# Reordering of PE and DVE work: held Q-projection units, the layer-0 conv gate inside the output projection, and the layer-1 row norm inside the first conv product

A Trainium2 kernel in Tile, reviewed for correctness before it was run.

## The reference

~~~python
import jax, jax.numpy as jnp
from jax import lax
import numpy as np
D_MODEL = 2048
BATCH = 1
SEQ = 128
DEPTH = 2
DEC_BATCH = 1
DEC_SEQ = 256
PAST_LEN = 128
GRID_W = 64
HEAD_DIM = 128
N_Q_HEADS = 8
N_KV_HEADS = 2
Q_PER_KV = N_Q_HEADS // N_KV_HEADS
ATT_WIDTH = N_Q_HEADS * HEAD_DIM
KV_WIDTH = N_KV_HEADS * HEAD_DIM
CONV_WIDTH = D_MODEL - ATT_WIDTH
CONF_WIDTH = 31
SHORT_WIDTH = 3
WINDOW = 128
Q_BLOCK = 128
ROPE_THETA = 10000.0
EPS = 1e-6
NEG_INF = -1e30
IN0 = 3 * CONV_WIDTH + 2 * ATT_WIDTH + 2 * KV_WIDTH
IN1 = 4 * CONV_WIDTH + 2 * ATT_WIDTH + 2 * KV_WIDTH
kernel_name = "hybrid_dit_prefix_context_step"
def _split(x, sizes):
    idx, acc = [], 0
    for s in sizes[:-1]:
        acc += s
        idx.append(acc)
    return jnp.split(x, idx, axis=-1)
def rms_norm(x, g):
    xf = x.astype(jnp.float32)
    y = xf * lax.rsqrt(jnp.mean(xf * xf, axis=-1, keepdims=True) + EPS)
    return (y * g.astype(jnp.float32)).astype(x.dtype)
def layer_norm(x, g, b):
    xf = x.astype(jnp.float32)
    mu = jnp.mean(xf, axis=-1, keepdims=True)
    var = jnp.mean(jnp.square(xf - mu), axis=-1, keepdims=True)
    y = (xf - mu) * lax.rsqrt(var + EPS)
    return (y * g.astype(jnp.float32) + b.astype(jnp.float32)).astype(x.dtype)
def adaln(cond, w_mod, b_mod):
    m = jax.nn.silu(cond) @ w_mod + b_mod
    shift, scale, gate = jnp.split(m, 3, axis=-1)
    return shift[:, None, :], scale[:, None, :], gate[:, None, :]
def depthwise_conv(x, w):
    k = w.shape[0]
    return lax.conv_general_dilated(
        x, w[:, None, :].astype(x.dtype), window_strides=(1,),
        padding=[(k // 2, k // 2)], dimension_numbers=("NWC", "WIO", "NWC"),
        feature_group_count=x.shape[-1])
def rope_tables(n_tokens):
    rows = n_tokens // GRID_W
    r = jnp.repeat(jnp.arange(rows), GRID_W).astype(jnp.float32)
    col = jnp.tile(jnp.arange(GRID_W), rows).astype(jnp.float32)
    half = HEAD_DIM // 2
    inv = ROPE_THETA ** (-jnp.arange(0, half, 2, dtype=jnp.float32) / half)
    ang_r = r[:, None] * inv
    ang_c = col[:, None] * inv
    ang = jnp.concatenate([ang_r, ang_r, ang_c, ang_c], axis=-1)
    return jnp.cos(ang)[None, :, None, :], jnp.sin(ang)[None, :, None, :]
def _rot_half(u):
    u1, u2 = jnp.split(u, 2, axis=-1)
    return jnp.concatenate([-u2, u1], axis=-1)
def apply_rope(x, cos, sin):
    xr, xc = jnp.split(x, 2, axis=-1)
    xrot = jnp.concatenate([_rot_half(xr), _rot_half(xc)], axis=-1)
    return (x.astype(jnp.float32) * cos + xrot.astype(jnp.float32) * sin).astype(x.dtype)
def attend(q, k, v, bias, sink):
    s = jnp.einsum("bqhgd,bkhd->bhgqk", q, k).astype(jnp.float32) * (HEAD_DIM ** -0.5)
    if bias is not None:
        s = s + bias
    if sink is None:
        p = jax.nn.softmax(s, axis=-1)
    else:
        sk = sink.astype(jnp.float32).reshape(N_KV_HEADS, Q_PER_KV)[None, :, :, None, None]
        sk = jnp.broadcast_to(sk, s.shape[:-1] + (1,))
        p = jax.nn.softmax(jnp.concatenate([s, sk], axis=-1), axis=-1)[..., :-1]
    return jnp.einsum("bhgqk,bkhd->bqhgd", p.astype(v.dtype), v)
def dense_attention(q, k, v, sink):
    bn, s, h, hd = q.shape
    nb = s // Q_BLOCK
    qb = q.reshape(bn, nb, Q_BLOCK, N_KV_HEADS, Q_PER_KV, hd).swapaxes(0, 1)
    out = lax.map(lambda qi: attend(qi, k, v, None, sink), qb)
    return out.swapaxes(0, 1).reshape(bn, s, h * hd)
def window_attention(q, k, v, k_ctx, v_ctx, sink):
    bn, s, h, hd = q.shape
    nb = s // Q_BLOCK
    span = Q_BLOCK + 2 * WINDOW
    n_ctx = k_ctx.shape[1]
    pad = ((0, 0), (WINDOW, WINDOW), (0, 0), (0, 0))
    kp = jnp.pad(k, pad)
    vp = jnp.pad(v, pad)
    qb = q.reshape(bn, nb, Q_BLOCK, N_KV_HEADS, Q_PER_KV, hd).swapaxes(0, 1)
    ctx_bias = jnp.zeros((Q_BLOCK, n_ctx), jnp.float32)
    def block(args):
        qi, bi = args
        start = bi * Q_BLOCK
        kb = lax.dynamic_slice_in_dim(kp, start, span, axis=1)
        vb = lax.dynamic_slice_in_dim(vp, start, span, axis=1)
        qpos = start + jnp.arange(Q_BLOCK)
        kpos = start - WINDOW + jnp.arange(span)
        valid = ((kpos[None, :] >= 0) & (kpos[None, :] < s)
                 & (jnp.abs(qpos[:, None] - kpos[None, :]) <= WINDOW))
        bias = jnp.concatenate(
            [ctx_bias, jnp.where(valid, 0.0, NEG_INF).astype(jnp.float32)], axis=-1)
        return attend(qi, jnp.concatenate([k_ctx, kb], axis=1),
                      jnp.concatenate([v_ctx, vb], axis=1), bias, sink)
    out = lax.map(block, (qb, jnp.arange(nb)))
    return out.swapaxes(0, 1).reshape(bn, s, h * hd)
def mixer_even(h, w_in, conv_w, conv_b, ln_g, ln_b, qn_g, kn_g, w_out, rope, ctx_kv):
    bn, s, _ = h.shape
    proj = h @ w_in
    ga, gb, gate_a, q, k, v, gate_b = _split(
        proj, [CONV_WIDTH, CONV_WIDTH, CONV_WIDTH, ATT_WIDTH, KV_WIDTH, KV_WIDTH, ATT_WIDTH])
    a = ga * jax.nn.sigmoid(gb)
    a = depthwise_conv(a, conv_w) + conv_b
    a = jax.nn.silu(layer_norm(a, ln_g, ln_b)) * jax.nn.silu(gate_a)
    q = rms_norm(q.reshape(bn, s, N_Q_HEADS, HEAD_DIM), qn_g)
    k = rms_norm(k.reshape(bn, s, N_KV_HEADS, HEAD_DIM), kn_g)
    v = v.reshape(bn, s, N_KV_HEADS, HEAD_DIM)
    if ctx_kv is None:
        k_all, v_all = k, v
    else:
        q = apply_rope(q, *rope)
        k = apply_rope(k, *rope)
        k_all = jnp.concatenate([ctx_kv[0], k], axis=1)
        v_all = jnp.concatenate([ctx_kv[1], v], axis=1)
    b = dense_attention(q, k_all, v_all, None) * jax.nn.silu(gate_b)
    return jnp.concatenate([a, b], axis=-1) @ w_out, k, v
def mixer_odd(h, w_in, sink, short_w, w_out, rope, ctx_kv):
    bn, s, _ = h.shape
    proj = h @ w_in
    q, k, v, gate_c, db, dc, dx, gate_d = _split(
        proj, [ATT_WIDTH, KV_WIDTH, KV_WIDTH, ATT_WIDTH,
               CONV_WIDTH, CONV_WIDTH, CONV_WIDTH, CONV_WIDTH])
    q = q.reshape(bn, s, N_Q_HEADS, HEAD_DIM)
    k = k.reshape(bn, s, N_KV_HEADS, HEAD_DIM)
    v = v.reshape(bn, s, N_KV_HEADS, HEAD_DIM)
    if ctx_kv is None:
        c_out = dense_attention(q, k, v, sink)
    else:
        q = apply_rope(q, *rope)
        kr = apply_rope(k, *rope)
        c_out = window_attention(q, kr, v, ctx_kv[0], ctx_kv[1], sink)
    c_out = c_out * jax.nn.silu(gate_c)
    d_out = db * depthwise_conv(dc * dx, short_w) * jax.nn.silu(gate_d)
    return jnp.concatenate([c_out, d_out], axis=-1) @ w_out, k, v
def setup_inputs(seed: int = 0) -> dict:
    key = jax.random.key(seed)
    ks = iter(jax.random.split(key, 40))
    f32 = jnp.float32
    def nrm(shape, scale):
        return jax.random.normal(next(ks), shape, f32) * scale
    def gain(n):
        return 1.0 + nrm((n,), 0.02)
    d = D_MODEL
    kv_shape = (DEC_BATCH, PAST_LEN, N_KV_HEADS, HEAD_DIM)
    return {
        "x_prompt": nrm((BATCH, SEQ, d), 1.0),
        "x_sample": nrm((DEC_BATCH, DEC_SEQ, d), 1.0),
        "cache_k0": nrm(kv_shape, 1.0),
        "cache_v0": nrm(kv_shape, 1.0),
        "cache_k1": nrm(kv_shape, 1.0),
        "cache_v1": nrm(kv_shape, 1.0),
        "c": nrm((DEC_BATCH, d), 1.0),
        "c_ctx": nrm((d,), 1.0),
        "mod_w0": nrm((d, 3 * d), 0.5 * d ** -0.5),
        "mod_b0": nrm((3 * d,), 0.01),
        "norm_g0": gain(d),
        "w_in0": nrm((d, IN0), d ** -0.5),
        "conv_w0": nrm((CONF_WIDTH, CONV_WIDTH), CONF_WIDTH ** -0.5),
        "conv_b0": nrm((CONV_WIDTH,), 0.01),
        "ln_g0": gain(CONV_WIDTH),
        "ln_b0": nrm((CONV_WIDTH,), 0.01),
        "q_norm_g0": gain(HEAD_DIM),
        "k_norm_g0": gain(HEAD_DIM),
        "w_out0": nrm((d, d), d ** -0.5),
        "mod_w1": nrm((d, 3 * d), 0.5 * d ** -0.5),
        "mod_b1": nrm((3 * d,), 0.01),
        "norm_g1": gain(d),
        "w_in1": nrm((d, IN1), d ** -0.5),
        "sink1": nrm((N_Q_HEADS,), 0.5),
        "short_w1": nrm((SHORT_WIDTH, CONV_WIDTH), SHORT_WIDTH ** -0.5),
        "w_out1": nrm((d, d), d ** -0.5),
        "final_norm_g": gain(d),
    }
def reference(x_prompt, x_sample, cache_k0, cache_v0, cache_k1, cache_v1, c, c_ctx,
              mod_w0, mod_b0, norm_g0, w_in0, conv_w0, conv_b0, ln_g0, ln_b0,
              q_norm_g0, k_norm_g0, w_out0,
              mod_w1, mod_b1, norm_g1, w_in1, sink1, short_w1, w_out1, final_norm_g):
    rope = rope_tables(x_sample.shape[1])
    caches = [(cache_k0, cache_v0), (cache_k1, cache_v1)]
    mods = [(mod_w0, mod_b0, norm_g0), (mod_w1, mod_b1, norm_g1)]
    cond_ctx = c_ctx[None, :]
    xp, xs = x_prompt, x_sample
    new_kv = []
    for layer in range(DEPTH):
        w_mod, b_mod, g = mods[layer]
        sh, sc, gt = adaln(cond_ctx, w_mod, b_mod)
        hp = rms_norm(xp, g) * (1.0 + sc) + sh
        sh2, sc2, gt2 = adaln(c, w_mod, b_mod)
        hs = rms_norm(xs, g) * (1.0 + sc2) + sh2
        if layer % 2 == 0:
            op, kc, vc = mixer_even(hp, w_in0, conv_w0, conv_b0, ln_g0, ln_b0,
                                    q_norm_g0, k_norm_g0, w_out0, rope, None)
            os_, _, _ = mixer_even(hs, w_in0, conv_w0, conv_b0, ln_g0, ln_b0,
                                   q_norm_g0, k_norm_g0, w_out0, rope, caches[layer])
        else:
            op, kc, vc = mixer_odd(hp, w_in1, sink1, short_w1, w_out1, rope, None)
            os_, _, _ = mixer_odd(hs, w_in1, sink1, short_w1, w_out1, rope, caches[layer])
        new_kv.append((kc, vc))
        xp = xp + gt * op
        xs = xs + gt2 * os_
    y_prompt = rms_norm(xp, final_norm_g)
    y_sample = rms_norm(xs, final_norm_g)
    return (y_prompt, y_sample, new_kv[0][0], new_kv[0][1], new_kv[1][0], new_kv[1][1])
_drawn_inputs = setup_inputs
def setup_inputs(seed=0):
    import zlib
    import numpy as np
    out = dict(_drawn_inputs(seed))
    spreads = {}
    factors = {'cache_k0': 8.0,
     'cache_v0': 8.0,
     'cache_k1': 8.0,
     'cache_v1': 6.589,
     'mod_b0': 4.294,
     'norm_g0': 2.989,
     'conv_b0': 8.0,
     'ln_g0': 8.0,
     'ln_b0': 26.677,
     'q_norm_g0': 8.0,
     'k_norm_g0': 2.889,
     'mod_b1': 4.314,
     'norm_g1': 2.85,
     'sink1': 64.0,
     'final_norm_g': 8.547}
    for name, (base, spread) in spreads.items():
        noise = np.random.default_rng([zlib.crc32(name.encode()), seed]).standard_normal(out[name].shape)
        drawn = base * np.exp(spread * noise) if base else spread * noise
        out[name] = __import__('jax').numpy.asarray(drawn.astype(out[name].dtype))
    for name, factor in factors.items():
        out[name] = (out[name] * factor).astype(out[name].dtype)
    return out
~~~

## The kernel before

This version passed the check below.

Parts that the change does not touch are left out, as marked.

~~~python
from contextlib import ExitStack, contextmanager
import numpy as np
import concourse.bass as bass
import concourse.bacc as bacc
import concourse.tile as tile
from concourse import mybir
from concourse._compat import with_exitstack
from concourse.bass_utils import run_bass_kernel_spmd
F32 = mybir.dt.float32
F32R = mybir.dt.float32r
AF = mybir.ActivationFunctionType
ALU = mybir.AluOpType
AX = mybir.AxisListType
PSUM = bass.MemoryType.PSUM
SYNC = mybir.DependencyInfo(mybir.DependencyClass.Sync, mybir.DependencyReason.DATA)
NOSYNC = mybir.DependencyInfo(mybir.DependencyClass.NoSync, mybir.DependencyReason.DATA)
P = 128
D = 2048
KC = D // P
T = 384
TS = T + 2
NT = 3
SEQ = 128
DEC = 256
HD = 128
NH = 8
NKV = 2
CW = 1024
CONF = 31
HALF = CONF // 2
PADW = HALF + SEQ + HALF + DEC + HALF
CVW = PADW - 2 * HALF
S0 = SEQ + HALF
EPS = 1e-6
LATER = 4000
NRAW = 6
NHI = 3
NLO = 3
FILL = 3
R0 = 1.7
SCALE_AT = (9, 11)
RA = 0.9
RB = 0.8
GRID_W = 64
GROUPS = ((0, 0, SEQ), (1, SEQ, T))
@with_exitstack
def trunk(ctx: ExitStack, tc: tile.TileContext, d: dict, o: dict):
    nc = tc.nc
    const = ctx.enter_context(tc.tile_pool(name="const", bufs=1))
    big = ctx.enter_context(tc.tile_pool(name="big", bufs=1))
    wp = ctx.enter_context(tc.tile_pool(name="wp", bufs=NRAW))
    tmp = ctx.enter_context(tc.tile_pool(name="tmp", bufs=2))
    small = ctx.enter_context(tc.tile_pool(name="small", bufs=2))
    ps_acc = ctx.enter_context(tc.tile_pool(name="ps_acc", bufs=5, space=PSUM))
    ps_aux = ctx.enter_context(tc.tile_pool(name="ps_aux", bufs=2, space=PSUM))
    ps_gv = ctx.enter_context(tc.tile_pool(name="ps_gv", bufs=1, space=PSUM))
    def aux(name):
        return ps_aux.tile([P, 512], F32, tag="aux", name=name)
    def acc(name):
        return ps_acc.tile([P, 512], F32, tag="acc", name=name)
    ident = const.tile([P, P], F32, name="ident")
    nc.sync.dma_start(ident, d["ident"])
    vecs = const.tile([P, NV], F32, name="vecs")
    nc.scalar.dma_start(vecs, d["vecs"])
# ... lines 65 to 69 left out
    ones = const.tile([P, 1], F32, name="ones")
    nc.vector.memset(ones, 1.0)
    mhalf = const.tile([P, 1], F32, name="mhalf")
    nc.vector.memset(mhalf, -0.5)
    cst = const.tile([P, 2 * KC + 30], F32, name="cst")
    nc.vector.memset(cst, 0.0)
    for g, name in enumerate(("c_ctx", "c")):
        nc.scalar.activation(cst[:, g:2 * KC:2], vec(name), AF.Silu)
    def side_load(dst, src):
        ins = nc.gpsimd.dma_start(dst, src).ins
        if order["hold"] is not None:
            tc.add_manual_dep(ins, order["hold"].name, SYNC, reason="side loads wait")
    order = {"last": None, "split": None, "hold": None, "must": None, "halves": 0}
    def sync_load(dst, src):
        ins = nc.sync.dma_start(dst, src).ins
        if order["last"] is not None:
            tc.add_manual_dep(ins, order["last"].name, NOSYNC, reason="load order")
        order["last"] = ins
    def load_w(w, k0, nk, f0, nf, raw=None):
        if raw is None:
            raw = wp.tile([P, nk, nf], F32, tag="raw", name="raw")
        sync_load(raw, w[:, k0:k0 + nk, f0:f0 + nf])
        return raw
    base = tc.cur_priority
    mods = {}
    ring = {"slots": [], "n": 0}
    def ring_slot():
        if not ring["slots"]:
            return None
        ring["n"] += 1
        return ring["slots"][ring["n"] % len(ring["slots"])]
    def gemv_block(w, f0, nf, stat, done):
        nk = 2048 // nf
        st = {}
        def unit(u):
            if u == 0:
                st["ps"] = ps_gv.tile([P, 512], F32, tag="gv", name="gv")
            ps = st["ps"]
            slot = ring_slot()
            if slot is not None:
                raws = [load_w(w, nk * u, nk, f0, nf, slot.rearrange("p (k f) -> p k f", f=nf))]
            else:
                raws = [load_w(w, nk * u + nk // 2 * i, nk // 2, f0, nf) for i in range(2)]
            for i in range(nk):
                g = i % 4
                k = nk * u + i
                raw = raws[i * len(raws) // nk]
                nc.tensor.matmul(ps[32 * g:32 * g + 32, :nf], lhsT=stat(k), rhs=raw[:, i % raw.shape[1], :],
                                 start=(k < 4), stop=(k >= KC - 4))
            if nk * (u + 1) == KC:
                gs = tmp.tile([P, 512], F32, tag="gs", name="gs", bufs=1)
                nc.scalar.copy(gs[:, :nf], ps[:, :nf])
                done(gs, ps)
        return [lambda u=u: unit(u) for u in range(KC // nk)]
    def mod_tile(layer, part):
        m = const.tile([P, KC, 2], F32, name=f"mod{layer}{part}")
        mods[layer, part] = m
        return m
    def mod_finish(layer, part, sl, parts):
# ... lines 129 to 131 left out
        dst = mods[layer, part][:, sl, :]
        if parts is not None:
            nc.vector.tensor_reduce(dst, parts, AX.X, ALU.add)
        bb = b[:, sl].unsqueeze(2).broadcast_to([P, n, 2])
        nc.vector.tensor_tensor(dst, dst, bb, ALU.add)
        if part == 1:
            gg = gn[:, sl].unsqueeze(2).broadcast_to([P, n, 2])
            nc.vector.scalar_tensor_tensor(dst, dst, 1.0, gg, ALU.add, ALU.mult)
    def mod_part(layer, part, widths=(512, 512, 512, 512), f0=0):
        if (layer, part) not in mods:
            mod_tile(layer, part)
        def consume(f0, nf, gs, pc):
            n = nf // P
            for i in range(n):
                nc.tensor.transpose(pc[:, i * P:(i + 1) * P], gs[:, i * P:(i + 1) * P], ident)
            sl = slice(f0 // P, (f0 + nf) // P)
            mod_finish(layer, part, sl, pc[:, :nf].rearrange("p (k g r) -> p k r g", g=4, r=32)[:, :, 0:2, :])
        units = []
        for nf in widths:
            units += gemv_block(d[f"mod_w{layer}"][4 * part + f0 // 512], f0 % 512, nf, lambda k: cst[:, 2 * k:2 * k + 32],
                                lambda gs, ps, f0=f0, nf=nf: consume(f0, nf, gs, ps))
            f0 += nf
        return units
    crow = const.tile([P, 2, D], F32, name="crow")
    def load_crow():
# ... lines 157 to 161 left out
    def mod_rows(layer, part, j, slots, behind=None):
        if (layer, part) not in mods:
            mod_tile(layer, part)
        *slots, junk = slots
        n = junk.shape[1]
        sm = const.tile([P, 4, 2, D // n], F32, name=f"sm{layer}{part}{j}")
        with later(LATER):
            for i in range(4):
                for h in range(D // n):
                    raw = slots[turn["n"] % len(slots)]
                    turn["n"] += 1
                    side_load(raw, d[f"modT{layer}"][16 * part + 4 * j + i, :, h * n:(h + 1) * n])
                    for g in range(2):
                        ins = nc.vector.tensor_tensor_reduce(out=raw if g else junk, in0=raw, in1=crow[:, g, h * n:(h + 1) * n],
                                                             scale=1.0, scalar=0.0, op0=ALU.mult, op1=ALU.add,
                                                             accum_out=sm[:, i, g, h:h + 1]).ins
                        if behind is not None:
                            tc.add_manual_dep(ins, behind.name, NOSYNC, reason="not before its place")
        def done():
            sl = slice(4 * j, 4 * j + 4)
            if n == D:
                nc.vector.tensor_copy(mods[layer, part][:, sl, :], sm[:, :, :, 0])
            mod_finish(layer, part, sl, None if n == D else sm)
        return done
    def pow_half(dst):
        nc.gpsimd.tensor_tensor(dst, dst, mhalf.broadcast_to([P, dst.shape[1]]), ALU.pow)
    def rsqrt(x):
        y = small.tile(list(x.shape), F32, tag="ny", name="ny")
        t = small.tile(list(x.shape), F32, tag="nt", name="nt")
# ... lines 191 to 193 left out
        for n in range(3):
            nc.vector.tensor_tensor(t, y, y, ALU.mult)
            nc.vector.scalar_tensor_tensor(t, t, -0.5, x, ALU.mult, ALU.mult)
            nc.vector.scalar_tensor_tensor(x if n == 2 else y, t, 1.5, y, ALU.add, ALU.mult)
    def rstd_cols(parts, mean, name, behind=None):
        ps = aux(name)
        for n, av in enumerate(parts):
            for t in range(NT):
                order["sum"] = nc.tensor.matmul(ps[:, t:t + 1], lhsT=av[:, t * P:(t + 1) * P], rhs=ones,
                                                start=(n == 0 and t == 0),
                                                stop=(n == len(parts) - 1 and t == NT - 1)).ins
                if behind is not None:
                    tc.add_manual_dep(order["sum"], behind.name, NOSYNC, reason="not before its place")
        rs = const.tile([P, NT], F32, name=name)
        nc.vector.tensor_scalar(rs, ps[:, :NT], 1.0 / mean, EPS, ALU.mult, ALU.add)
        (pow_half if behind is None else rsqrt)(rs)
        return rs
    def by_token(rs, name):
        pb = aux(name)
        dgs = tmp.tile([P, T], F32, tag="wk", name="diag", bufs=4)
        for t in range(NT):
            dg = dgs[:, t * P:(t + 1) * P]
            nc.vector.tensor_scalar(dg, ident, rs[:, t:t + 1], None, ALU.mult)
            nc.tensor.matmul(pb[:, t * P:(t + 1) * P], lhsT=ones.broadcast_to([P, P]), rhs=dg, start=True, stop=True)
        return pb[:, :T]
    def rstd_rows(rs, name):
        pb = by_token(rs, name)
        rb = tmp.tile([P, T], F32, tag="rb", name="rb", bufs=1)
        nc.scalar.copy(rb, pb)
        return rb
    x = {"T": big.tile([P, KC, T], F32, tag="bigA", name="xT")}
    def square_sum(eng):
        av = tmp.tile([P, T], F32, tag="sacc", name="sacc", bufs=1)
        def each(f):
            if f == 0:
                nc.scalar.activation(av, x["T"][:, f, :], AF.Square)
            else:
                s = tmp.tile([P, T], F32, tag="wk", bufs=4, name="sqf")
# ... lines 232 to 234 left out
    hhi = big.tile([P, KC, TS], F32R, name="hhi")
    hlo = big.tile([P, KC, TS], F32R, name="hlo")
    def split(dst_hi, dst_lo, src):
        nc.scalar.copy(dst_hi, src)
        order["split"] = nc.vector.tensor_tensor(dst_lo, src, dst_hi.bitcast(F32), ALU.subtract).ins
    def make_h(layer, k):
        if layer == 1:
            h = tmp.tile([P, T], F32, tag="wk", bufs=4, name="h1")
# ... lines 243 to 251 left out
    def scale_norm(layer, dst, k, rb):
        for g, c0, c1 in GROUPS:
            ins = nc.vector.scalar_tensor_tensor(dst[:, c0:c1], x["T"][:, k, c0:c1], mods[layer, 1][:, k, g:g + 1],
                                                 rb[:, c0:c1], ALU.mult, ALU.mult).ins
            tc.add_manual_dep(ins, order["split"].name, NOSYNC, reason="weights first")
# ... lines 257 to 265 left out
    def pump():
        bg["due"] += bg["rate"]
        while bg["due"] >= bg["set"] - 1e-6 and gemv_q:
            bg["due"] -= bg["set"]
            for _ in range(bg["set"]):
# ... lines 271 to 291 left out
    def load_split(w, k0, nk, nf):
        raw = load_w(w, k0, nk, 0, nf)
        hi = wp.tile([P, nk, nf], F32R, tag="whi", name="whi", bufs=NHI)
        lo = wp.tile([P, nk, nf], F32R, tag="wlo", name="wlo", bufs=NLO)
        split(hi, lo, raw)
        return hi, lo
    def tok_unit(pp, w, u):
        for hf in range(2):
            hi, lo = load_split(w, 4 * u + 2 * hf, 2, 512)
            for i in range(2):
                k = 4 * u + 2 * hf + i
                for t in range(NT):
                    tt = slice(t * P, (t + 1) * P)
                    for n, (x, y) in enumerate(((hhi, hi), (hhi, lo), (hlo, hi))):
                        nc.tensor.matmul(pp[t], lhsT=x[:, k, tt], rhs=y[:, i, :],
                                         start=(k == 0 and n == 0), stop=(k == KC - 1 and n == 2))
    def proj_tok(w, evac, before=None):
        pp = [acc(f"pt{t}") for t in range(NT)]
        for u in range(4):
# ... lines 311 to 314 left out
        for t in range(NT):
            evac(t, pp[t])
    def feat_unit(pp, w, u, n, begin, end):
        for hf in range(2):
            hi, lo = load_split(w, 8 * u + 4 * hf, 4, 256)
            order["halves"] += 1
            for j in range(2):
                fj = slice(j * P, (j + 1) * P)
                for i in range(4):
                    k = 8 * u + 4 * hf + i
                    for m, (x, y) in enumerate(((hi, hhi), (hi, hlo), (lo, hhi))):
                        ins = nc.tensor.matmul(pp[j][:, :n], lhsT=x[:, i, fj], rhs=y[:, k, :n],
                                               start=(begin and k % 8 == 0 and m == 0),
                                               stop=(end and k % 8 == 7 and m == 2)).ins
                        if order["must"] and order["must"][1] == order["halves"]:
                            tc.add_manual_dep(ins, order["must"][0].name, NOSYNC, reason="not behind this place")
                            order["must"] = None
                        order["product"] = ins
            for _ in range(FILL):
                if fill_q:
                    fill_q.pop(0)()
        pump()
    def pair():
        return [acc(f"pf{j}") for j in range(2)]
    def proj_feat(w, evac, units=(0, 1), n=T):
        pp = pair()
        for u in units:
            feat_unit(pp, w, u, n, u == units[0], u == units[1])
        for j in range(2):
            evac(j, pp[j])
    rope = const.tile([P, 2, 2, HD], F32, name="rope")
    nsink = const.tile([P, NH], F32, name="nsink")
    sink = const.tile([P, NH], F32, name="sink")
    tables = {}
    def load_tables():
        side_load(rope, d["rope"])
        side_load(sink, d["sink1"].rearrange("(a f) -> a f", a=1).broadcast_to([P, NH]))
# ... lines 352 to 376 left out
    def qkv_state(layer):
        kv = big.tile([P, 2048], F32, tag="kv", name="kv")
# ... lines 379 to 383 left out
    def nat_tiles():
        return [big.tile([P, NH + NKV, HD], F32, tag="att", name=f"nat{t}", bufs=3) for t in range(NT)]
    KCOL = (0, 2 * P, 3 * P)
    VSLOT = (0, 2, 3)
    def head_norms(nat, mix):
        sq = mix[:, 0, :HD]
        n = NH + NKV
        ss = small.tile([P, NT * n], F32, tag="ss", name="ss", bufs=1)
# ... lines 392 to 397 left out
    def qkv_tile(layer, t, kT, v, nat, mix, base, ss=None):
        x = nat[t]
        scratch = mix[:, 8 - base:16 - base, :].rearrange("p c t -> p (c t)")
        w0 = 1792 if layer else 0
        rw = scratch[:, w0:w0 + 1280].rearrange("p (h c) -> p h c", c=HD)
        gqk, grope = tables["q"]
        if layer == 0:
# ... lines 405 to 407 left out
            for i, h0, h1 in ((1, NH, NH + NKV), (0, 0, NH)):
                xx = x[:, h0:h1, :]
                if t == 0:
                    nc.vector.tensor_tensor(xx, xx, gqk[:, i, :].unsqueeze(1).broadcast_to([P, h1 - h0, HD]), ALU.mult)
                else:
                    rope_apply(xx, xx, h1 - h0, grope[:, i, 0, t - 1, :], grope[:, i, 1, t - 1, :], rw[:, h0:h1, :])
        elif t > 0:
# ... lines 415 to 422 left out
        for q in range(2):
# ... lines 424 to 426 left out
            nc.scalar.activation(mix[:, base + 4 * q:base + 4 * q + 4, t * P:(t + 1) * P],
                                 pq.rearrange("p (h c) -> p h c", h=4), AF.Copy, scale=float(HD) ** -0.5)
    def attend(layer, t, kv, kT, v, mix, base):
        nk = 1 if t == 0 else 3
        c0 = 0 if t == 0 else P
        slots = (0,) if t == 0 else (1, 2, 3)
        h0 = base + 4 * kv
        nm = small.tile([P, 4], F32, tag="nm", name="nm")
        den = small.tile([P, 4], F32, tag="den", name="den")
        pr = big.tile([P, 4, 3 * P], F32, tag="att", name="pr", bufs=3)
        for h in range(4):
            ps = aux("s_ps")[:, :nk * P]
            nc.tensor.matmul(ps, lhsT=mix[:, h0 + h, t * P:(t + 1) * P], rhs=kT[:, kv, c0:c0 + nk * P],
                             start=True, stop=True)
            if layer == 1 and t > 0:
                sl = slice(2 * P, 3 * P) if t == 1 else slice(P, 2 * P)
                nc.vector.tensor_tensor(ps[:, sl], ps[:, sl], tables["tri"][:, t - 1, :], ALU.add)
            nc.vector.tensor_reduce(nm[:, h:h + 1], ps, AX.X, ALU.max, negate=True)
# ... lines 445 to 447 left out
        if layer == 1:
            se = small.tile([P, 4], F32, tag="se", name="se")
# ... lines 450 to 455 left out
        pT = big.tile([P, 3, 512], F32, tag="att", name="pT", bufs=3)
        for j in range(nk):
            pp = aux("pT_ps")
            for h in range(4):
                nc.tensor.transpose(pp[:, h * P:(h + 1) * P], pr[:, h, j * P:(j + 1) * P], ident)
            nc.scalar.copy(pT[:, j, :], pp)
        po = aux("o_ps")
        for j in range(nk):
            nc.tensor.matmul(po, lhsT=v[:, slots[j], kv * HD:(kv + 1) * HD], rhs=pT[:, j, :],
                             start=(j == 0), stop=(j == nk - 1))
        nc.scalar.copy(mix[:, h0:h0 + 4, t * P:(t + 1) * P], po.rearrange("p (h c) -> p h c", h=4))
    def qkv_evacs(v, nat, rs=None):
        def ev_q(q):
            def ev(t, ps):
                dst = nat[t][:, 4 * q:4 * q + 4, :]
                src = ps.rearrange("p (h c) -> p h c", h=4)
                if rs is None:
                    nc.scalar.copy(dst, src)
                else:
                    nc.scalar.activation(dst, src, AF.Copy, scale=rs[:, t:t + 1])
            return ev
        def ev_kv(t, ps):
            nc.scalar.copy(nat[t][:, NH:, :], ps[:, :256].rearrange("p (h c) -> p h c", h=2))
            nc.scalar.copy(v[:, VSLOT[t], :], ps[:, 256:])
        return ev_q(0), ev_q(1), ev_kv
    def shift_bias(ps):
        b = small.tile([P, 2], F32, tag="sb", name="sb", bufs=4)
        nc.scalar.copy(b, ps[:, T:TS])
        return b
    def biased(out, ps, func, b):
        for g, c0, c1 in GROUPS:
            nc.scalar.activation(out[:, c0:c1], ps[:, c0:c1], func, bias=b[:, g:g + 1])
    def gate_mul(mix, base):
        def ev(c):
            def go(j, ps):
                sg = tmp.tile([P, T], F32, tag="wk", bufs=4, name="sg")
                nc.scalar.activation(sg, ps[:, :T], AF.Silu)
                m = mix[:, base + c + j, :]
                nc.vector.tensor_tensor(m, m, sg, ALU.mult)
            return go
        return ev
    def out_proj(layer, w, mix, units, each, split_first=0, split_last=0, between=None):
        gate = mods[layer, 2]
        for k in (*range(8 * units[0], 8 * units[0] + 8), *range(8 * units[1], 8 * units[1] + 8)):
            split(hhi[:, k, :T], hlo[:, k, :T], mix[:, k, :])
        def ev(fb):
            def go(j, ps):
                f = 2 * fb + j
                if layer == 0:
                    s = tmp.tile([P, T], F32, tag="wk", bufs=4, name="go")
                    for g, c0, c1 in GROUPS:
                        nc.scalar.activation(s[:, c0:c1], ps[:, c0:c1], AF.Copy, scale=gate[:, f, g:g + 1])
                    nc.vector.tensor_tensor(x["T"][:, f, :], x["T"][:, f, :], s, ALU.add)
                else:
                    for g, c0, c1 in GROUPS:
                        nc.vector.scalar_tensor_tensor(x["T"][:, f, c0:c1], ps[:, c0:c1], gate[:, f, g:g + 1],
                                                       x["T"][:, f, c0:c1], ALU.mult, ALU.add)
                each(f)
            return go
        def by_halves(fbs, units, between=None):
            held = {fb: pair() for fb in fbs}
            for fb, pp in held.items():
                feat_unit(pp, w[fb], units[0], T, True, False)
            if between:
                between()
            for fb, pp in held.items():
                feat_unit(pp, w[fb], units[1], T, False, True)
                for j in range(2):
                    ev(fb)(j, pp[j])
        by_halves(range(split_first), units)
        for fb in range(split_first, 8 - split_last):
            proj_feat(w[fb], ev(fb), units)
        by_halves(range(8 - split_last, 8), units[::-1], between)
    w0 = d["wf0"]
    ring_a = big.tile([P, 3, 2048], F32, tag="bigB", name="ring")
    ring_b = big.tile([P, 8 * PADW], F32, tag="apad", name="ring2")
    ring["slots"] = [ring_a[:, 0], ring_a[:, 1], ring_a[:, 2], ring_b[:, :2048]]
    def q_unit(k):
        hi, lo = load_split(d["wq0"][0], k, 1, 1024)
        for b in range(2):
            for t in range(NT):
                tt = slice(t * P, (t + 1) * P)
                for n, (x, y) in enumerate(((hhi, hi), (hhi, lo), (hlo, hi))):
                    nc.tensor.matmul(pq[b][t], lhsT=x[:, k, tt], rhs=y[:, 0, 512 * b:512 * b + 512],
                                     start=(k == 0 and n == 0), stop=(k == KC - 1 and n == 2))
    widths = (256, 256, 512, 512, 512)
    scale_q = mod_part(0, 1, widths)
    pq = [[acc("q0") for t in range(NT)], [acc("q1"), acc("q1"), aux("q1")]]
    av, square = square_sum(nc.gpsimd)
    k0 = 0
    for j, nf in enumerate(widths):
        n = nf // P
        with first():
            for _ in range(2048 // (2048 // nf * P)):
                scale_q.pop(0)()
            sync_load(x["T"][:, k0:k0 + n, :], d["xT"][:, k0:k0 + n, :])
            for k in range(k0, k0 + n):
                make_h(0, k)
        last = j == len(widths) - 1
        if last:
            for k in range(k0, KC):
                square(k)
        for k in range(k0, k0 + n):
            q_unit(k)
            if not last:
                square(k)
            elif k == k0 + 1:
                rs0 = rstd_cols([av], D, "rs0")
                rb0 = rstd_rows(rs0, "rb0")
        k0 += n
    order["hold"] = order["split"]
    load_tables()
    load_crow()
# ... lines 569 to 571 left out
    for t in range(NT):
        eq0(t, pq[0][t])
        eq1(t, pq[1][t])
    cw = const.tile([P, 8, 34], F32, name="cw")
    side_load(cw, d["cw"])
    order["hold"] = None
    shift_q = mod_part(0, 0)
    def shifted(u):
# ... lines 580 to 582 left out
        for k in range(4 * u, 4 * u + 4):
            h = tmp.tile([P, T], F32, tag="wk", bufs=4, name="h32")
# ... lines 585 to 588 left out
    mix = big.tile([P, KC, T], F32, tag="bigB", name="mix0")
# ... lines 590 to 595 left out
    nc.gpsimd.tensor_copy(sst[:, :, 0:2], mods[0, 0])
    def add_bias(b, gs, pb):
        for g, ts in ((0, (0,)), (1, (1, 2))):
            nc.tensor.matmul(pb, lhsT=selb[:, g, :], rhs=gs, start=True, stop=True)
            for t in ts:
                x = nat[t][:, 4 * b:4 * b + 4, :]
                nc.vector.tensor_tensor(x, x, pb.rearrange("p (h c) -> p h c", h=4), ALU.add)
    bias_q = [f for b in range(2) for f in
              gemv_block(d["wq0"][0], 512 * b, 512, lambda k: sst[:, k, :], lambda gs, ps, b=b: add_bias(b, gs, ps))]
    apad = big.tile([P, 8, PADW], F32, tag="apad", name="apad")
    nc.gpsimd.memset(apad, 0.0)
    def attention0():
        ss = head_norms(nat, mix)
# ... lines 609 to 613 left out
    def conv_steps(c):
        st = {}
        def tap(j):
            if j == 0:
                st["o"] = tmp.tile([P, CVW], F32, tag="cv", name="cv", bufs=2)
                nc.scalar.activation(st["o"], apad[:, c, 0:CVW], AF.Identity, scale=cw[:, c, 0:1], bias=vcol("conv_b0", c))
            else:
                nc.vector.scalar_tensor_tensor(st["o"], apad[:, c, j:j + CVW], cw[:, c, j:j + 1], st["o"], ALU.mult, ALU.add)
        def done():
            nc.scalar.copy(apad[:, c, 0:SEQ], st["o"][:, 0:SEQ])
            nc.scalar.copy(apad[:, c, SEQ:T], st["o"][:, S0:S0 + DEC])
        return [lambda j=j: tap(j) for j in range(CONF)] + [done]
    bg["rate"] = R0
    lent = big.tile([P, KC * T], F32, tag="bigA", name="lent")
# ... lines 628 to 635 left out
    for fb in range(4):
        sgs = []
        def ev_gb(j, ps, sgs=sgs):
            sg = tmp.tile([P, T], F32, tag="wk", bufs=4, name="sgb")
            nc.scalar.activation(sg, ps[:, :T], AF.Sigmoid)
            sgs.append(sg)
        def ev_ga(j, ps, sgs=sgs, fb=fb):
            c = 2 * fb + j
            for g, c0, c1 in GROUPS:
                p0 = HALF if g == 0 else HALF + S0
                nc.vector.tensor_tensor(apad[:, c, p0:p0 + c1 - c0], ps[:, c0:c1], sgs[j][:, c0:c1], ALU.mult)
            with later(LATER):
                for f in conv_steps(c):
                    f()
        proj_feat(w0[4 + fb], ev_gb)
        proj_feat(w0[fb], ev_ga)
        if fb == 1:
            attention0()
# ... lines 654 to 656 left out
    def area(tag, n):
        return big.tile([P, {"apad": 8 * PADW, "att": 1280}.get(tag, 1024)], F32, tag=tag, name="area", bufs=n)
    ln = {}
    room = big.tile([P, 2048], F32, tag="kv", name="area")
    vring = [room[:, :1024], room[:, 1024:]] + [area("att", 3)[:, :1024] for _ in range(2)]
    def ln_mean():
        av = tmp.tile([P, T], F32, tag="sacc", name="lsum", bufs=1)
        nc.vector.tensor_tensor(av, apad[:, 0, :T], apad[:, 1, :T], ALU.add)
        for c in range(2, 8):
            nc.vector.tensor_tensor(av, av, apad[:, c, :T], ALU.add)
        pm = aux("mean")
        ins = nc.tensor.matmul(pm[:, :T], lhsT=ones.broadcast_to([P, P]), rhs=av, start=True, stop=True).ins
        tc.add_manual_dep(ins, order["product"].name, NOSYNC, reason="not before its place")
        order["must"] = (ins, order["halves"] + 5)
        ln["m"] = tmp.tile([P, T], F32, tag="rb", name="mean", bufs=1)
        nc.scalar.activation(ln["m"], pm[:, :T], AF.Copy, scale=1.0 / CW)
    def ln_center(c):
        nc.vector.tensor_tensor(apad[:, c, :T], apad[:, c, :T], ln["m"], ALU.subtract)
        if c == 0:
            ln["v"] = tmp.tile([P, T], F32, tag="sacc", name="lvar", bufs=1)
            nc.scalar.activation(ln["v"], apad[:, c, :T], AF.Square)
        else:
            s = tmp.tile([P, T], F32, tag="wk", bufs=4, name="sql")
            nc.scalar.activation(s, apad[:, c, :T], AF.Square)
            nc.vector.tensor_tensor(ln["v"], ln["v"], s, ALU.add)
    def ln_out(c):
        ln["out"] = nc.vector.tensor_tensor(apad[:, c, :T], apad[:, c, :T], ln["r"], ALU.mult).ins
        nc.scalar.activation(apad[:, c, :T], apad[:, c, :T], AF.Silu, scale=vcol("ln_g0", c), bias=vcol("ln_b0", c))
    bg["rate"] = RB
    for fb in range(4):
        def ev_a(j, ps, fb=fb):
            nc.scalar.activation(mix[:, 2 * fb + j, :], ps[:, :T], AF.Silu)
        proj_feat(w0[8 + fb], ev_a)
    evb = gate_mul(mix, 8)
    for fb in range(4):
        proj_feat(w0[12 + fb], evb(2 * fb))
        if fb == 0:
            ln_mean()
            for c in range(8):
                ln_center(c)
        if fb == 1:
            drain(gemv_q)
            ring["slots"] = []
            x["T"] = big.tile([P, KC, T], F32, tag="bigA", name="xT2")
            side_load(x["T"], d["xT"])
            ln["r"] = rstd_rows(rstd_cols([ln["v"]], CW, "rsl", order["product"]), "rbl")
            for c in range(8):
                ln_out(c)
            shifts.append(mod_rows(1, 0, 3, vring, ln["out"]))
            scales = [mod_rows(1, 1, j, vring, ln["out"]) for j in (1, 2, 3)]
    for c in range(8):
        nc.vector.tensor_tensor(mix[:, c, :], mix[:, c, :], apad[:, c, :T], ALU.mult)
    av, square = square_sum(nc.vector)
    def each(f):
        square(f)
        if f in SCALE_AT:
            scales.pop(0)()
            if f == SCALE_AT[1]:
                for done in shifts:
                    done()
    def ahead():
        drain(gemv_q)
        for k in range(8):
            make_h(1, k)
    out_proj(0, d["w_out0"], mix, (1, 0), each, 2, 2, ahead)
    for k in range(8, KC):
        if k == 12:
            scales.pop(0)()
        make_h(1, k)
    split(hhi[:, :, T:], hlo[:, :, T:], mods[1, 0])
    rb1 = rstd_rows(rstd_cols([av], D, "rs1"), "rb1")
    mix = big.tile([P, KC, T], F32, tag="bigB", name="mix1")
    w1 = d["wf1"]
    kT, v = qkv_state(1)
    epad = big.tile([P, 8, PADW], F32, tag="apad", name="epad")
    nc.gpsimd.memset(epad, 0.0)
    def short_conv(c):
        e = epad[:, c, :]
        b = HALF - 1
        cv = tmp.tile([P, CVW], F32, tag="cv", name="cv1", bufs=2)
        nc.vector.tensor_scalar(cv, e[:, b:b + CVW], cw[:, c, 31:32], None, ALU.mult)
        nc.vector.scalar_tensor_tensor(cv, e[:, b + 1:b + 1 + CVW], cw[:, c, 32:33], cv, ALU.mult, ALU.add)
        for g, c0, c1 in GROUPS:
            f0 = 0 if g == 0 else S0
            nc.vector.scalar_tensor_tensor(mix[:, 8 + c, c0:c1], e[:, b + 2 + f0:b + 2 + f0 + c1 - c0], cw[:, c, 33:34],
                                           cv[:, f0:f0 + c1 - c0], ALU.mult, ALU.add)
    def conv_pair(fb, free):
        dcs = []
        def ev_dc(j, ps):
            s = tmp.tile([P, T], F32, tag="wk", bufs=4, name="dcs")
            if free:
                b = shift_bias(ps)
                nc.vector.tensor_tensor(s, ps[:, :T], rb1, ALU.mult)
                biased(s, s, AF.Identity, b)
            else:
                nc.scalar.copy(s, ps[:, :T])
            dcs.append(s)
        def ev_dx(j, ps):
            c = 2 * fb + j
            if free:
                b = shift_bias(ps)
                x = tmp.tile([P, T], F32, tag="wk", bufs=4, name="dxs")
                nc.vector.tensor_tensor(x, ps[:, :T], rb1, ALU.mult)
            for g, c0, c1 in GROUPS:
                p0 = HALF if g == 0 else HALF + S0
                e = epad[:, c, p0:p0 + c1 - c0]
                if free:
                    nc.vector.scalar_tensor_tensor(e, x[:, c0:c1], b[:, g:g + 1], dcs[j][:, c0:c1], ALU.add, ALU.mult)
                else:
                    nc.vector.tensor_tensor(e, ps[:, c0:c1], dcs[j][:, c0:c1], ALU.mult)
            short_conv(c)
        kw = dict(n=TS) if free else {}
        proj_feat(w1[8 + fb], ev_dc, **kw)
        proj_feat(w1[12 + fb], ev_dx, **kw)
    spare = [big.tile([P, 2, T], F32, tag="att", name="spare", bufs=3) for _ in range(2)]
    scaled = {k: spare[k // 2 - 4][:, k % 2, :] if 8 <= k < 12 else mix[:, k, :] for k in range(KC)}
    conv_pair(0, True)
    fill_q.extend((lambda k=k: scale_norm(1, scaled[k], k, rb1)) for k in range(KC))
    conv_pair(1, True)
    nat = nat_tiles()
    eq0, eq1, ekv = qkv_evacs(v, nat)
    proj_tok(d["wt1"][0], eq0,
# ... lines 779 to 791 left out
    vring = [t[:, i * 1024:(i + 1) * 1024] for t in (area("apad", 1), big.tile([P, 2048], F32, tag="kv", name="area"))
             for i in range(t.shape[1] // 1024)]
    gates = [mod_rows(1, 2, j, vring) for j in range(4)]
    def ev_db(c):
# ... lines 796 to 799 left out
    for fb in range(4):
        proj_feat(w1[4 + fb], ev_db(2 * fb))
    evd = gate_mul(mix, 8)
    for fb in range(4):
        proj_feat(w1[16 + fb], evd(2 * fb))
    for done in gates:
        done()
    evc = gate_mul(mix, 0)
    for fb in range(4):
        proj_feat(w1[fb], evc(2 * fb), (1, 0))
    y = []
    av, square = square_sum(nc.gpsimd)
    tail = []
    def y_block(q, t, new=aux, after=True):
        py = new("y_ps")
        for i in range(4):
            ins = nc.tensor.transpose(py[:, i * P:(i + 1) * P], x["T"][:, 4 * q + i, t * P:(t + 1) * P], ident).ins
            if after:
                tc.add_manual_dep(ins, order["sum"].name, NOSYNC, reason="sums first")
        return py
    def each(f):
        if not y:
            y.append(big.tile([P, NT, D], F32, tag="bigB", name="y"))
        if f < KC - 2:
            square(f)
        else:
            tail.append(tmp.tile([P, T], F32, tag="wk", bufs=4, name="sqf"))
            nc.scalar.activation(tail[-1], x["T"][:, f, :], AF.Square)
        nc.vector.tensor_scalar(x["T"][:, f, :], x["T"][:, f, :], vcol("final_norm_g", f), None, ALU.mult)
        if f % 4 == 1 and f > 4:
            q = f // 4 - 1
            nc.scalar.copy(y[0][:, 0, 512 * q:512 * q + 512], y_block(q, 0, after=False))
    out_proj(1, d["w_out1"], mix, (1, 0), each)
    rs2 = rstd_cols([av, *tail], D, "rs2")
    mid = [y_block(q, 1, acc) for q in range(3)]
    y = y[0]
    def finish(t, c0, c1, src, act):
        dst = o["y_prompt"][0] if t == 0 else o["y_sample"][0, (t - 1) * P:t * P, :]
        if act:
            nc.scalar.activation(y[:, t, c0:c1], src, AF.Copy, scale=rs2[:, t:t + 1])
# ... lines 840 to 849 left out
_VECS = (("c_ctx", 16), ("c", 16), ("norm_g0", 16), ("mod_b0", 48), ("norm_g1", 16), ("mod_b1", 48),
         ("conv_b0", 8), ("ln_g0", 8), ("ln_b0", 8), ("final_norm_g", 16))
VECS, NV = {}, 0
# ... lines 853 to 855 left out
_AS_IS = ("cache_v0", "cache_v1", "q_norm_g0", "k_norm_g0", "sink1")
_OUTS = [("y_prompt", (1, SEQ, D)), ("y_sample", (1, DEC, D)),
# ... lines 858 to 903 left out
def kernel(**inputs):
# ... lines 905 to 908 left out
    for name, a in arrays.items():
        d[name[3:]] = nc.dram_tensor(name, a.shape, mybir.dt.from_np(a.dtype), kind="ExternalInput").ap()
    for name, shape in _OUTS:
        o[name] = nc.dram_tensor(f"out_{name}", shape, F32, kind="ExternalOutput").ap()
# ... lines 913 to 917 left out
~~~

## The change

The change fills tensor-engine gaps. In the opening loop the last Q-projection unit of each middle block is held back, so its two halves run while the next block's modulation vectors are copied out and reduced. The layer-0 conv gate moves between the two halves of the output projection's operand splits, so products over the attention half can start sooner. The layer-1 RMS row scale is computed after the first half of the first conv product instead of before it, with the Newton rsqrt on VectorE.

~~~diff
--- before.py
+++ after.py
@@ -113,10 +113,11 @@
             for i in range(nk):
                 g = i % 4
                 k = nk * u + i
                 raw = raws[i * len(raws) // nk]
-                nc.tensor.matmul(ps[32 * g:32 * g + 32, :nf], lhsT=stat(k), rhs=raw[:, i % raw.shape[1], :],
-                                 start=(k < 4), stop=(k >= KC - 4))
+                ins = nc.tensor.matmul(ps[32 * g:32 * g + 32, :nf], lhsT=stat(k), rhs=raw[:, i % raw.shape[1], :],
+                                       start=(k < 4), stop=(k >= KC - 4)).ins
+            order["burst"] = ins
             if nk * (u + 1) == KC:
                 gs = tmp.tile([P, 512], F32, tag="gs", name="gs", bufs=1)
                 nc.scalar.copy(gs[:, :nf], ps[:, :nf])
                 done(gs, ps)
@@ -142,9 +143,9 @@
             mod_tile(layer, part)
         def consume(f0, nf, gs, pc):
             n = nf // P
             for i in range(n):
-                nc.tensor.transpose(pc[:, i * P:(i + 1) * P], gs[:, i * P:(i + 1) * P], ident)
+                order["turned"] = nc.tensor.transpose(pc[:, i * P:(i + 1) * P], gs[:, i * P:(i + 1) * P], ident).ins
             sl = slice(f0 // P, (f0 + nf) // P)
             mod_finish(layer, part, sl, pc[:, :nf].rearrange("p (k g r) -> p k r g", g=4, r=32)[:, :, 0:2, :])
         units = []
         for nf in widths:
@@ -335,11 +336,13 @@
                     fill_q.pop(0)()
         pump()
     def pair():
         return [acc(f"pf{j}") for j in range(2)]
-    def proj_feat(w, evac, units=(0, 1), n=T):
+    def proj_feat(w, evac, units=(0, 1), n=T, halfway=None):
         pp = pair()
         for u in units:
+            if halfway and u == units[1]:
+                halfway()
             feat_unit(pp, w, u, n, u == units[0], u == units[1])
         for j in range(2):
             evac(j, pp[j])
     rope = const.tile([P, 2, 2, HD], F32, name="rope")
@@ -493,12 +496,15 @@
                 m = mix[:, base + c + j, :]
                 nc.vector.tensor_tensor(m, m, sg, ALU.mult)
             return go
         return ev
-    def out_proj(layer, w, mix, units, each, split_first=0, split_last=0, between=None):
+    def out_proj(layer, w, mix, units, each, split_first=0, split_last=0, between=None, halfway=None):
         gate = mods[layer, 2]
-        for k in (*range(8 * units[0], 8 * units[0] + 8), *range(8 * units[1], 8 * units[1] + 8)):
-            split(hhi[:, k, :T], hlo[:, k, :T], mix[:, k, :])
+        for u in units:
+            if u == units[1] and halfway:
+                halfway()
+            for k in range(8 * u, 8 * u + 8):
+                split(hhi[:, k, :T], hlo[:, k, :T], mix[:, k, :])
         def ev(fb):
             def go(j, ps):
                 f = 2 * fb + j
                 if layer == 0:
@@ -529,21 +535,23 @@
     w0 = d["wf0"]
     ring_a = big.tile([P, 3, 2048], F32, tag="bigB", name="ring")
     ring_b = big.tile([P, 8 * PADW], F32, tag="apad", name="ring2")
     ring["slots"] = [ring_a[:, 0], ring_a[:, 1], ring_a[:, 2], ring_b[:, :2048]]
-    def q_unit(k):
-        hi, lo = load_split(d["wq0"][0], k, 1, 1024)
+    def q_unit(k, w=None, behind=None):
+        hi, lo = w or load_split(d["wq0"][0], k, 1, 1024)
         for b in range(2):
             for t in range(NT):
                 tt = slice(t * P, (t + 1) * P)
                 for n, (x, y) in enumerate(((hhi, hi), (hhi, lo), (hlo, hi))):
-                    nc.tensor.matmul(pq[b][t], lhsT=x[:, k, tt], rhs=y[:, 0, 512 * b:512 * b + 512],
-                                     start=(k == 0 and n == 0), stop=(k == KC - 1 and n == 2))
+                    ins = nc.tensor.matmul(pq[b][t], lhsT=x[:, k, tt], rhs=y[:, 0, 512 * b:512 * b + 512],
+                                           start=(k == 0 and n == 0), stop=(k == KC - 1 and n == 2)).ins
+                    if behind is not None:
+                        tc.add_manual_dep(ins, behind[b].name, NOSYNC, reason="behind the next block's vectors")
     widths = (256, 256, 512, 512, 512)
     scale_q = mod_part(0, 1, widths)
     pq = [[acc("q0") for t in range(NT)], [acc("q1"), acc("q1"), aux("q1")]]
     av, square = square_sum(nc.gpsimd)
-    k0 = 0
+    k0, held = 0, None
     for j, nf in enumerate(widths):
         n = nf // P
         with first():
             for _ in range(2048 // (2048 // nf * P)):
@@ -551,13 +559,19 @@
             sync_load(x["T"][:, k0:k0 + n, :], d["xT"][:, k0:k0 + n, :])
             for k in range(k0, k0 + n):
                 make_h(0, k)
         last = j == len(widths) - 1
+        if held is not None:
+            q_unit(k0 - 1, held, (order["burst"], order["turned"]))
+            held = None
         if last:
             for k in range(k0, KC):
                 square(k)
         for k in range(k0, k0 + n):
-            q_unit(k)
+            if j > 0 and not last and k == k0 + n - 1:
+                held = load_split(d["wq0"][0], k, 1, 1024)
+            else:
+                q_unit(k)
             if not last:
                 square(k)
             elif k == k0 + 1:
                 rs0 = rstd_cols([av], D, "rs0")
@@ -703,10 +717,11 @@
             for c in range(8):
                 ln_out(c)
             shifts.append(mod_rows(1, 0, 3, vring, ln["out"]))
             scales = [mod_rows(1, 1, j, vring, ln["out"]) for j in (1, 2, 3)]
-    for c in range(8):
-        nc.vector.tensor_tensor(mix[:, c, :], mix[:, c, :], apad[:, c, :T], ALU.mult)
+    def conv_gate():
+        for c in range(8):
+            nc.vector.tensor_tensor(mix[:, c, :], mix[:, c, :], apad[:, c, :T], ALU.mult)
     av, square = square_sum(nc.vector)
     def each(f):
         square(f)
         if f in SCALE_AT:
@@ -717,15 +732,17 @@
     def ahead():
         drain(gemv_q)
         for k in range(8):
             make_h(1, k)
-    out_proj(0, d["w_out0"], mix, (1, 0), each, 2, 2, ahead)
+    out_proj(0, d["w_out0"], mix, (1, 0), each, 2, 2, ahead, conv_gate)
     for k in range(8, KC):
         if k == 12:
             scales.pop(0)()
         make_h(1, k)
     split(hhi[:, :, T:], hlo[:, :, T:], mods[1, 0])
-    rb1 = rstd_rows(rstd_cols([av], D, "rs1"), "rb1")
+    rb1 = tmp.tile([P, T], F32, tag="rb", name="rb", bufs=1)
+    def norm_rows():
+        nc.scalar.copy(rb1, by_token(rstd_cols([av], D, "rs1", order["product"]), "rb1"))
     mix = big.tile([P, KC, T], F32, tag="bigB", name="mix1")
     w1 = d["wf1"]
     kT, v = qkv_state(1)
     epad = big.tile([P, 8, PADW], F32, tag="apad", name="epad")
@@ -765,9 +782,9 @@
                 else:
                     nc.vector.tensor_tensor(e, ps[:, c0:c1], dcs[j][:, c0:c1], ALU.mult)
             short_conv(c)
         kw = dict(n=TS) if free else {}
-        proj_feat(w1[8 + fb], ev_dc, **kw)
+        proj_feat(w1[8 + fb], ev_dc, halfway=norm_rows if fb == 0 else None, **kw)
         proj_feat(w1[12 + fb], ev_dx, **kw)
     spare = [big.tile([P, 2, T], F32, tag="att", name="spare", bufs=3) for _ in range(2)]
     scaled = {k: spare[k // 2 - 4][:, k % 2, :] if 8 <= k < 12 else mix[:, k, :] for k in range(KC)}
     conv_pair(0, True)
~~~

## The check

The check is the build for the chip, then a run in the instruction-level simulator with its race detector on. The run must end, and the outputs must be finite and agree with the reference within bounds. The ways it can end:

A. it passes
B. a data race: two accesses to the same memory (SBUF, PSUM or DRAM) that nothing orders, a PSUM bank conflict among them
C. a semaphore race: a wait that different increments can meet, or an increment or clear that is not ordered with a wait and can change what the wait sees
D. deadlock or hang: instructions wait on each other for ever, whether the build finds the cycle, the simulator stops, or the run times out
E. NaN or inf turns up in an output or on the way
F. wrong values: finite, but they differ from the reference by more than the check allows
G. a read of memory that was never written or still holds another tile's data, or an access out of bounds
H. the build refuses the kernel: no space, an operand or instruction that the hardware rules do not allow, or a check of the builder such as low-precision accumulation
I. the chip stops the program with an error

## The review, before the run

**Held Q units.** With `widths = (256, 256, 512, 512, 512)`, the units held are k = 3, 7 and 11. Each is consumed right after the next block's `make_h`. The last block holds nothing, so none of the 16 units is lost.

The order of accumulation into `pq[b][t]` is still k = 0..15. `start` falls on k = 0 and `stop` on k = 15, both outside the held path. `square(k)` still runs once for every k. `w or load_split(...)` receives a non-empty tuple.

**The `behind` targets.** The loop pops 2 units for nf = 256 and 4 for nf = 512, which equals `KC // nk` in each case. The next block's `gemv_block` is therefore fully traced. `order["burst"]` is its last matmul and `order["turned"]` its last transpose. Both are PE instructions traced earlier, so a NOSYNC edge is legal and points backwards.

**Slots under the hold.** This place deserves the least trust.
- A held unit keeps one of three `whi` and one of three `wlo` slots across a block.
- Between the hold and the release there is no other `load_split`, because the gemv takes its weights through `ring["slots"]`.
- After k = 3 is held, k = 4 and k = 5 fill the other two slots, and k = 6 waits for k = 3.
- k = 3 waits for the transposes, which wait for the ACT copy into `gs`, which waits for gemv matmuls whose ring slots were read by earlier gemv units. Nothing there waits on k = 4 or later.
- The k = 6 copy cannot enter ACT's queue ahead of the `gs` copy, since its slot becomes free only once unit 3 is placed.
- The `sync_load` chain keeps its order: raw k = 3, gemv weights, x, raw k = 4.

**PSUM.** `pq` holds five `acc` banks and one `aux` bank; the gemv has its own `ps_gv` bank. Interleaving Q matmuls with the `gs` copy touches different banks.

**Conv gate.** `out_proj(0, ..., (1, 0), ...)` splits `mix[:, 8:16]`, calls `conv_gate()`, then splits `mix[:, 0:8]`. The gate writes only c < 8, so every split reads final data. The closure runs before `mix` is rebound to `mix1`. `epad` takes the `apad` slot only after the gate's reads. Layer 1 passes no `halfway`, so its splits keep their old order.

**Row norm.**
- `rb1` is allocated early but first written in `norm_rows`. That call sits before unit 1 of `proj_feat(w1[8], ...)`, hence before `ev_dc`, `ev_dx` and `scale_norm` read it.
- The `rb` tag has one slot. Its previous tile `ln["r"]` is last read in `ln_out`, and no other `rb` tile falls between.
- At the call, `av` is still the VectorE square sum. It is rebound only after layer 1's gates.
- `fb == 0` occurs in the one visible call `conv_pair(0, True)`, and const name `rs1` is still used once.
- The sums follow `order["product"]`, the last matmul of unit 0. Unit 0 needs `hhi[:, 0:8]` and the shift columns, neither of which uses `rb1`, so there is no cycle.
- Two `aux` banks serve `rs1` and `rb1`, and the pair takes two of five `acc` banks.
- The `dgs` tile (`wk`, four slots) follows the `h1` tiles. Those are released by the splits without needing `rb1`. The `dcs` tiles come after it.

**Numerics.** Passing `behind` switches `pow_half` to `rsqrt`. The update `y*(1.5 - 0.5*x*y*y)` runs three times, with the last write into `x`. The starting guess is among the omitted lines. The same routine already serves the layer-norm variance, so it is expected to cover this range. Its scratch tiles follow `x.shape`, and `[P, NT]` is the shape already used for `rsl`.

**Other checks.** `order["sum"]` is set again by `rs2` before the `y_block` calls that use it. `order["must"]` is consumed long before `norm_rows`. No written-once or start flag moved, and every transfer remains under Tile's own dependencies.

Chances: A 88%, B 1%, C 1%, D 5%, E 1%, F 2%, G 1%, H 1%, I 0%.

Forecast: A

## The result

The version passed the check. It also gave the right result on a Trainium2 chip.

## Which parts matter

Each of these was run through the same check:

- the change without its part at lines 721 to 769 (from `out_proj(0, d["w_out0"], mix, (1, 0), each, 2, 2, ahead)`) of the kernel before: gave wrong values ("output 0 (1, 128, 2048): relative error 1.263e+00 (under 2e-2 is asked for); farthest at (0, 119, 1942): -67.82723236083984 for 37.193363189697266 / output 1 (1, 256, 2048): relative error 9.481e-01 (under 2e-2 is asked for); farthest at (0, 143, 477): -49.15201187133789 for 45.88872146606445 / output 2 (1, 128, 2, 128): relative error 5.354e-07 (under 2e-2 is asked for); farthest at (0, 31, 0, 57): 0.49953535199165344 for 0.49954426288604736")

## Why

**Conv gate.** `conv_gate` multiplies `mix[:, c, :]` by `apad[:, c, :T]` for c < 8. `out_proj` gets `units = (1, 0)`, so it splits `mix[:, 8:16]`, calls `halfway()`, then splits `mix[:, 0:8]`. Tile tracks the gate's write and the split's read of `mix`, so the traced order fixes the values.

The left-out run decides how much the call matters. With lines 721 to 769 of the earlier kernel kept as they were, the loop had already become a function and `out_proj` was still called with `ahead` alone, so nothing called the function. Output 0 came back with relative error 1.263e+00 and output 1 with 9.481e-01.

Output 2, the layer-0 key, stayed at 5.354e-07, because it is made before the gate. That fits `mix[:, 0:8]` carrying only `Silu` of `gate_a`, without the convolution branch. The same part also holds both `rb1` edits, but leaving it out restores the old row norm and the old product call together, and these agree with each other.

A smaller slip would do similar harm: with `units = (0, 1)` the gate would run after `mix[:, 0:8]` had been split (not run).

**Held Q units.** The widths give blocks of k = 0–1, 2–3, 4–7, 8–11 and 12–15. The condition `j > 0 and not last and k == k0 + n - 1` holds k = 3, 7 and 11. Each is consumed before the next block's first `load_split`, so one `whi` and one `wlo` slot of three are pinned at that point.

The edges point back to `order["burst"]` and `order["turned"]`, PE instructions already traced, and their inputs do not wait on a later Q unit. Accumulation stays k = 0..15, so `start=(k == 0 and n == 0)` and `stop=(k == KC - 1 and n == 2)` fall outside the held units. A forgotten held unit would lose one k from the sum; an edge from a held unit to a PE instruction that needs its result would deadlock (neither run).

**Row norm.** `rb1` is created early but first written in `norm_rows`, called when `u == units[1]`. That precedes every reader: `ev_dc` and `ev_dx` run after the units, and `scale_norm` comes later still.

Unit 0 uses k = 0..7, whose `hhi` and `hlo` rows come from `ahead` plus the shift columns, and none of these needs `rb1`. The edge from the sums to `order["product"]` therefore closes no cycle. `order["product"]` is read inside the closure, so it is unit 0's last matmul.

`av` is still layer 0's square sum at that moment. Calling `norm_rows` after the evacuations would put their reads of `rb1` before its first write (not run).

**Numerics.** Passing `behind` selects `rsqrt`, three Newton steps from a starting guess in omitted lines, in place of `pow_half`. The pass shows the result was good enough for this input.

**Not settled.** No run leaves out the held units, the `behind` edges or the `rsqrt` choice alone. How close the passing outputs came is not printed, nor is whether time was saved.

## On a chip

The chip gave the right result, so the main question a simulator pass leaves open is answered for this input. According to the Trainium skill's page "PSUM — Partial Sum Buffer", two engines on one bank and quadrant at once raise an error rather than wait, and bits left by an earlier kernel persist. One good run does not prove every interleaving; here the held matmuls and the `gs` copy use separate banks, which is read from the code.

## The review in hindsight

The forecast was right. The deciding step was tracing three things to their consumer: the held units k = 3, 7 and 11, the gate between the two halves of the splits, and `rb1` written before unit 1. For the gate it wrote "splits `mix[:, 8:16]`, calls `conv_gate()`, then splits `mix[:, 0:8]`". That is the ordering whose call the left-out run showed to be indispensable.

Two weaknesses are real but small. It gave its least trust to the weight slots; no run tests that place alone, so the ranking is neither borne out nor refuted.

On numerics it said the Newton routine "is expected to cover this range" because the layer-norm variance already uses it. A different quantity having passed through the routine does not establish the range for layer 1's mean square. The starting guess is in omitted lines, so the pass closed this point where the argument had not.

## What to carry to other kernels

When inline work becomes a function that another routine must call, check that the call site changed with it, and that the callback sits after the last write of its inputs and before the first read of its outputs. In the left-out run the function existed but was never called: nothing failed to build, and of the three outputs printed, the two downstream of the gate went wrong while the layer-0 key did not. Comparing which outputs stay within bounds with those that break helps to place such an omission along the dataflow.
